# A change to a kernel

A Trainium2 kernel in Tile. Each change is traced through the code before it is run; then its result is given, and at the end why.

## The inputs

From the reference program:

~~~python
D_MODEL = 2048
BATCH = 1
SEQ = 256
DEPTH = 2
CHUNK = 64
PE_DIM = 256
EPS = 1e-6
RNN_WIDTH = 2048
RNN_BLOCKS = 16
RNN_BLOCK = 128
CONV_WIDTH = 4
LRU_C = 8.0
ATT_HEADS = 16
HEAD_DIM = 128
KV_HEADS = 4
ATT_WIDTH = 2048
KV_WIDTH = 512
IDX_HEADS = 16
IDX_DIM = 64
TOPK_MAX = 256
Q_BLOCK = 128
N_BUCKETS = 32
MAX_DISTANCE = 128
SG_CHUNK = 128
SG_GROUPS = 16
SG_GROUP = 128
SG_WIDTH = 2048
EVEN_SPLITS = (RNN_WIDTH, RNN_WIDTH, ATT_WIDTH, KV_WIDTH, KV_WIDTH, ATT_WIDTH, IDX_HEADS * IDX_DIM, IDX_DIM, IDX_HEADS)
EVEN_IN = 2 * RNN_WIDTH + 2 * ATT_WIDTH + 2 * KV_WIDTH + IDX_HEADS * IDX_DIM + IDX_DIM + IDX_HEADS
ODD_IN = 3 * SG_WIDTH
N_EVEN = (DEPTH + 1) // 2
N_ODD = DEPTH // 2
kernel_name = 'hybrid_rglru_dsa_sgu_trunk'
_first_inputs = setup_inputs
~~~

The reference program's inputs, by name, type and shape:

~~~text
x: float32 [1, 256, 2048]
p: float32 [2, 1, 256, 256]
norm_gain: float32 [2, 2048]
rel_bias: float32 [32, 16]
even_w_in: float32 [1, 2048, 10320]
conv_w: float32 [1, 4, 2048]
conv_b: float32 [1, 2048]
lru_w_r: float32 [1, 16, 128, 128]
lru_b_r: float32 [1, 16, 128]
lru_w_i: float32 [1, 16, 128, 128]
lru_b_i: float32 [1, 16, 128]
lru_lambda: float32 [1, 2048]
q_norm: float32 [1, 128]
k_norm: float32 [1, 128]
even_w_out: float32 [1, 4096, 2048]
odd_w_in: float32 [1, 2048, 6144]
sg_ln_g: float32 [1, 2048]
sg_ln_b: float32 [1, 2048]
sg_w_s: float32 [1, 16, 128, 128]
sg_b_s: float32 [1, 16, 128]
odd_w_out: float32 [1, 2048, 2048]
pe_w: float32 [2, 256, 2048]
pe_gate_norm: float32 [2, 2048]
pe_w_gate: float32 [2, 2048, 2048]
~~~

## The kernel

This version passes the check below. Parts that the changes do not touch are left out, as marked.

~~~python
from collections import deque
from contextlib import ExitStack
import concourse.bass as bass
import concourse.tile as tile
from concourse import mybir
from concourse._compat import with_exitstack
import concourse._compat as _compat
def _quiet(msg, *args, **kwargs):
    pass
_compat.warn_once_per_call_stack = _quiet
_compat.log.warn_once_per_call_stack = _quiet
bass.log.warn_once_per_call_stack = _quiet
F32 = mybir.dt.float32
F32R = mybir.dt.float32r
AF = mybir.ActivationFunctionType
OP = mybir.AluOpType
AX = mybir.AxisListType
PSUM = bass.MemoryType.PSUM
DRAM = bass.MemoryType.DRAM
T = 256
D = 2048
KT = 16
PAIRS = 8
H = 16
KV = 4
IH = 16
EPS = 1e-6
IDX_SCALE = (64 ** -0.5) * (16 ** -0.5)
NEG = -1e30
OUT_OF_RANGE = -3.0e38
TAKEN = -3.4e38
TAKEN_ABOVE = -3.39e38
GELU_C = 0.7978845608028654
GELU_A = 0.044715
C_NG = 0
C_PG = 32
C_CW = 64
C_CB = 128
C_BR = 144
C_BI = 160
C_LAM = 176
C_QN = 192
C_KN = 193
C_ALL = 194
N_BUCKET_COLS = 384
PAIRED = ('o',)
LOADS_AHEAD = 5
AHEAD = 3
class Kept(list):
    pass
class Chunk:
    def __init__(self, ap, cols, mm, half=False):
        self.ap, self.cols, self.mm, self.half = ap, cols, mm, half
        self.prev = self.next = self.raw = self.hl = None
        self.spawn = []
    def follows(self, prev):
        self.prev = prev
        if prev is not None:
            prev.next = self
class Trunk:
    def __init__(self, ctx, tc, a):
        self.tc, self.nc, self.a = tc, tc.nc, a
        pool = lambda name, bufs, **k: ctx.enter_context(tc.tile_pool(name=name, bufs=bufs, **k))
        self.const = pool("const", 1)
        self.small = pool("small", 4)
        self.wraw = pool("wraw", 14)
        self.whl = pool("whl", 5)
        self.buf = pool("buf", 52)
        self.ps = pool("ps", 8, space=PSUM)
        self.dram = pool("dram", 1, space=DRAM)
        self.chunks = []
        self.bg = []
        self.n = 0
        self.done = set()
    def name(self, s):
        self.n += 1
        return f"{s}{self.n}"
    def t(self, shape=(128, 512), dt=F32, name="t"):
        return self.buf.tile(list(shape), dt, tag="b", name=self.name(name))
    def sm(self, shape, name="s"):
        return self.small.tile(shape, F32, tag="s" + "x".join(map(str, shape)), name=self.name(name))
    def kept(self, shape, name="c"):
        return self.const.tile(list(shape), F32, name=self.name(name))
    def pa(self, name="pa"):
        return self.ps.tile([128, 512], F32, tag="a", name=self.name(name))
    def pg(self, name="pg"):
        return self.ps.tile([128, 512], F32, tag="a", name=self.name(name))
    def spawn(self, gen, delay=0):
        self.bg.append([delay, gen])
    def advance(self):
        for e in list(self.bg):
            if e[0] > 0:
                e[0] -= 1
                continue
            try:
                step = next(e[1])
                e[0] = (step or 1) - 1
            except StopIteration:
                self.bg.remove(e)
    def until(self, *keys):
        while not all(k in self.done for k in keys):
            yield
    def wl(self):
        i = self.wnext
        self.wnext += 1
        return [self.a["w"][i, :, o:o + 1024] for o in (0, 1024)]
    def issue_load(self, j):
        c = self.chunks[j]
        if c.prev is None:
            c.raw = self.wraw.tile([128, 1024], F32, tag="raw", name=self.name("raw"))
            self.nc.sync.dma_start(c.raw[:, :c.cols], c.ap)
    def issue_split(self, j):
        nc = self.nc
        c = self.chunks[j]
        raw = c.raw[:, :c.cols]
        hi = self.whl.tile([128, 1024], F32R, tag="hi", name=self.name("hi"))
        lo = self.whl.tile([128, 1024], F32R, tag="lo", name=self.name("lo"))
        nc.scalar.activation(hi[:, :c.cols], raw, AF.Copy)
        self.last_lo = nc.vector.tensor_tensor(lo[:, :c.cols], raw, hi[:, :c.cols].bitcast(F32), op=OP.subtract)
        c.hl = (hi, lo)
        if c.next is not None:
            c.next.raw = c.raw
            nc.gpsimd.dma_start(c.raw, c.next.ap, accum_op=OP.add)
    def feed(self, j, ahead=AHEAD):
        while self.next_split < len(self.chunks) and self.next_split <= j + ahead:
            while self.next_load < len(self.chunks) and self.next_load <= self.next_split + LOADS_AHEAD:
                self.issue_load(self.next_load)
                self.next_load += 1
            self.issue_split(self.next_split)
            self.next_split += 1
    def unit(self, aps, acts, post, n=512, nk=KT, bank=None, order=None):
        st = {}
        bank = bank or self.pg
        order = order or list(range(nk // 2))
        def mm(c):
            def f(hi, lo):
                if c == order[0]:
                    st["ps"] = [bank(), bank()]
                xs = acts()
                for t in range(2):
                    ts = slice(t * 128, (t + 1) * 128)
                    ps = st["ps"][t][:, :n]
                    for k in range(2):
# ... lines 144 to 146 left out
                        xh, xl = xh[:, kt % 2, ts], xl[:, kt % 2, ts]
                        self.nc.tensor.matmul(ps, xh, wh, start=(c == order[0] and k == 0), stop=False)
                        self.nc.tensor.matmul(ps, xh, wl, start=False, stop=False)
                        self.last_mm = self.nc.tensor.matmul(ps, xl, wh, start=False, stop=(c == order[-1] and k == 1))
                if c == order[-1]:
                    post(st["ps"])
            return f
        return [Chunk(aps[c], 2 * n, mm(c)) for c in order]
    def wunit(self, acts, post, order=None):
        return self.unit(sum((self.wl() for _ in range(4)), []), acts, post, order=order)
    def put(self, *lists):
        for x in lists:
            self.chunks += x
    def spair(self, p, acts, sums, post, order=(0, 1, 2, 3)):
        nc = self.nc
        blk = lambda b, c: self.a["w7"][p, b, c]
        st = {}
        x = lambda par, t: lambda j, i: acts()[j][i][:, par, t * 128:(t + 1) * 128]
        z = lambda n: lambda j, i: sums()[j][i][:, n]
        def first(b):
            if st.get(b) is None:
                st[b] = self.pg(b)
                return True
            return False
        def mm(b, a, c):
            def f(hi, lo):
                new = first(b)
                for k in range(2):
                    j = 2 * c + k
                    wh, wl = hi[:, k * 512:(k + 1) * 512], lo[:, k * 512:(k + 1) * 512]
                    ah, al = a(j, 0), a(j, 1)
                    nc.tensor.matmul(st[b], ah, wh, start=new and k == 0, stop=False, skip_group_check=True)
                    nc.tensor.matmul(st[b], al, wh, start=False, stop=False, skip_group_check=True)
                    self.last_mm = nc.tensor.matmul(st[b], ah, wl, start=False, stop=(c == order[3] and k == 1),
                                                    skip_group_check=True)
                if c == order[3]:
                    after[b].pop(0)()
            return f
        def z_p1():
            st["p1"] = self.t(name="p1")
            nc.scalar.activation(st["p1"], st["Z"], AF.Copy)
        def z_p2():
            st["c11"] = self.t(name="c11")
            nc.scalar.activation(st["c11"], st["Z"], AF.Copy)
        def v_p5():
            st["c22"] = self.t(name="c22")
            nc.vector.tensor_tensor(st["c22"], st["V"], st["p1"], op=OP.add)
        def u_p6():
            st["c12"] = self.t(name="c12")
            nc.vector.tensor_tensor(st["c12"], st["U"], st["p1"], op=OP.add)
        def v_p3():
            nc.vector.scalar_tensor_tensor(st["c12"], st["V"], -1.0, st["c12"], op0=OP.mult, op1=OP.subtract)
        def u_p7():
            nc.vector.scalar_tensor_tensor(st["c22"], st["U"], -1.0, st["c22"], op0=OP.mult, op1=OP.subtract)
            post[1](Kept([st["c12"], st["c22"]]))
        def u_p4():
            nc.vector.tensor_tensor(st["p1"], st["U"], st["p1"], op=OP.add)
            post[0](Kept([st["c11"], st["p1"]]))
        after = {"Z": [z_p1, z_p2], "V": [v_p5, v_p3], "U": [u_p6, u_p7, u_p4]}
        out, chains = [], {}
        for b, w, chain, a in (("Z", 0, 0, x(0, 0)), ("V", 1, 0, z(1)), ("Z", 2, 1, x(1, 0)), ("U", 3, 0, z(2)),
                               ("V", 3, 2, z(3)), ("U", 1, 2, z(0)), ("U", 2, 0, x(1, 1))):
            for i, c in enumerate(order):
                q = Chunk(blk(w, c), 1024, mm(b, a, c), half=i % 2 == 0)
                q.follows(chains.get((chain, c)))
                chains[chain, c] = q
                out.append(q)
        return out
    def zip(self, cs, pairs, tail=0, extra=((), ())):
        cs, ss = list(cs), []
        for i, p in enumerate(pairs):
            last = i + 1 == len(pairs)
            ss += p[0 if i == 0 else 4:20]
            ss += [None, *extra[0], *p[20:24], *extra[1]] if last and extra[0] else p[20:24]
            ss += ([None] * (2 if extra[1] else 3) if last else pairs[i + 1][:4]) + p[24:]
        n = len(ss) - ss.count(None)
        free = len(cs) - tail - ss.count(None)
        out, due = [], 0
        for q in ss:
            if q is None:
                out.append(cs.pop(0))
                continue
            out.append(q)
            due += free
            if due >= n:
                due -= n
                out.append(cs.pop(0))
        self.chunks += out + cs
    def sums(self, src, g):
        nc = self.nc
# ... lines 237 to 247 left out
    def split(self, src, gain=None, scale=None):
        nc = self.nc
        hi = self.t(src.shape, F32R, "xh")
        lo = self.t(src.shape, F32R, "xl")
        if gain is not None:
            for s in range(2):
                g = gain[:, s:s + 1]
                nc.scalar.activation(hi[:, s], src[:, s], AF.Copy, scale=g)
                nc.vector.scalar_tensor_tensor(lo[:, s], src[:, s], g, hi[:, s].bitcast(F32),
                                               op0=OP.mult, op1=OP.subtract)
        elif scale is not None:
            nc.scalar.activation(hi, src, AF.Copy, scale=scale)
            nc.vector.scalar_tensor_tensor(lo, src, scale, hi.bitcast(F32), op0=OP.mult, op1=OP.subtract)
        else:
            nc.scalar.activation(hi, src, AF.Copy)
            nc.vector.tensor_tensor(lo, src, hi.bitcast(F32), op=OP.subtract)
        return hi, lo
    def fm(self, a0, a1, name="fm"):
        pt = self.pa(name)
        with self.tc.issue_after(self.last_mm.ins):
            for k in range(2):
                for t, x in ((0, a0), (1, a1)):
                    self.nc.tensor.transpose(pt[:, k * T + t * 128:k * T + (t + 1) * 128],
                                             x[:, k * 128:(k + 1) * 128], self.ident)
        return pt.rearrange("p (a b) -> p a b", a=2)
    def rms(self, ss, key):
        nc = self.nc
        m = self.sm([128, 2])
        nc.vector.tensor_reduce(m, ss, axis=AX.X, op=OP.add)
        nc.vector.tensor_scalar(m, m, 1.0 / D, EPS, op0=OP.mult, op1=OP.add)
        r = self.kept([128, 4], "r" + key)
        nc.gpsimd.tensor_tensor(r[:, 0:2], m, self.mhalf[:, 0:2], op=OP.pow)
        nc.gpsimd.tensor_scalar(r[:, 2:4], r[:, 0:2], 0.5, None, op0=OP.mult)
        self.r[key] = r
        self.done.add("r" + key)
    def rt(self, key, t):
        return self.r[key][:, t:t + 1]
    def rth(self, key, t):
        return self.r[key][:, 2 + t:3 + t]
    def consts(self):
        nc, a = self.nc, self.a
        self.cols = self.kept([128, C_ALL], "cols")
        nc.sync.dma_start(self.cols, a["cols"])
        self.ident = self.kept([128, 128], "ident")
        nc.gpsimd.dma_start(self.ident, a["ident"])
        self.mhalf = self.kept([128, 8], "mhalf")
        nc.gpsimd.memset(self.mhalf, -0.5)
        warm = self.kept([128, 8], "warm")
        nc.scalar.activation(warm, self.mhalf, AF.Tanh)
        self.r = {}
    def bias_table(self):
        nc, a = self.nc, self.a
        rel = self.kept([32, H], "rel")
        nc.gpsimd.dma_start(rel, a["rel_bias"])
        oh = self.kept([32, N_BUCKET_COLS], "oh")
        nc.gpsimd.dma_start(oh, a["onehot"])
        yield 4
        ps = self.pa("bt")
        with self.tc.issue_after(self.last_mm.ins):
            nc.tensor.matmul(ps[:H, :N_BUCKET_COLS], rel, oh, start=True, stop=True)
        sb = self.t([H, N_BUCKET_COLS], name="bt")
        nc.scalar.activation(sb, ps[:H, :N_BUCKET_COLS], AF.Copy)
        bd = self.bias_d = self.dram.tile([H, 128, 512], F32, name="bias_d")
        yield
        nc.scalar.dma_start(bass.AP(tensor=bd.tensor, offset=bd.offset, ap=[[128 * 512, H], [513, 128], [1, 383]]),
                            sb[:, None, :383].to_broadcast([H, 128, 383]))
        self.done.add("bias")
    def lru_params(self):
        nc = self.nc
        lam = self.cols[:, C_LAM:C_LAM + 16]
        sm = lambda: self.kept([128, 16], "lp")
        ab, e, w, w2, acc, den = sm(), sm(), sm(), sm(), sm(), sm()
        self.sp2, self.spm4 = sm(), sm()
# ... lines 321 to 341 left out
    def idx_task(self, i, ps):
        nc = self.nc
        cp = lambda o, x: nc.scalar.activation(o, x, AF.Copy)
        if i == 0:
            self.iq = [[self.t(name="iq") for _ in range(2)] for _ in range(2)]
# ... lines 347 to 377 left out
    def iq_task(self, j):
# ... lines 379 to 386 left out
        for step in range(3):
# ... lines 388 to 397 left out
            if step < 2:
                ps = [self.pa("sc") for _ in range(2)]
                for c0, c1, q0 in ((0, 256, 128), (256, 384, 0)):
                    for b in (0, 64):
                        nc.tensor.matmul(ps[b // 64][:, c0:c1], iq[b:b + 64, step, q0:q0 + 128],
                                         self.ik[b:b + 64, 0:c1 - c0], start=True, stop=True)
                for i in range(2):
                    r = self.t([128, 384], name="rl")
                    nc.scalar.activation(r, ps[i][:, :384], AF.Relu)
                    rl.append((2 * step + i, r))
            if step == 1 and j < 3:
                self.spawn(self.iq_task(j + 1))
            yield 2
        if j == 3:
# ... lines 412 to 426 left out
    def evac(self, ps, key, name):
        out = []
        for t in range(2):
            x = ps[t] if isinstance(ps, Kept) else self.t(name=name)
            self.nc.scalar.activation(x, ps[t], AF.Copy, scale=self.rt(key, t))
            out.append(x)
        return out
    def head_sums(self, xs, ss):
        sq = self.t([128, 128], name="sq")
        for t in range(2):
            for h in range(4):
                x = xs[t][:, h * 128:(h + 1) * 128]
                self.nc.vector.scalar_tensor_tensor(sq, x, 1.0, x, op0=OP.mult, op1=OP.mult, accum_out=ss[:, t, h:h + 1])
    def flat(self, x):
        return x.rearrange("p a b -> p (a b)")
    def k_task(self, ps):
# ... lines 443 to 450 left out
        nc.vector.tensor_scalar(rk, ss, 1.0 / 128, EPS, op0=OP.mult, op1=OP.add)
        nc.gpsimd.tensor_tensor(self.flat(rk), self.flat(rk), self.mhalf, op=OP.pow)
        yield
        for t in range(2):
# ... lines 455 to 461 left out
        for p in range(2):
            pt = self.fm(ks[0][:, p * T:(p + 1) * T], ks[1][:, p * T:(p + 1) * T], "kt")
            kt = self.t([128, 2, T], name="kT")
            nc.scalar.activation(kt, pt, AF.Copy, scale=gg[:, 0:1])
            self.kT.append(kt)
        self.done.add("k")
    def v_task(self, ps):
        self.v = self.evac(ps, "x", "v")
        self.done.add("v")
        yield
    def q_task(self, g, ps):
# ... lines 473 to 478 left out
        nc.vector.tensor_scalar(rq, ss, 128 * EPS, None, op0=OP.add)
        nc.gpsimd.tensor_tensor(self.flat(rq), self.flat(rq), self.mhalf, op=OP.pow)
        self.rq[g] = rq
        qT = []
        for p in range(2):
            pt = self.fm(qs[0][:, p * T:(p + 1) * T], qs[1][:, p * T:(p + 1) * T], "qt")
            x = self.t([128, 2, T], name="qT")
            nc.scalar.activation(x, pt, AF.Copy)
            qT.append(x)
        yield
        yield from self.until("mask", "k", "v", "bias")
        for p in range(2):
            self.spawn(self.head_pair(g, p, qT[p]), 0)
            yield 5
    def head_pair(self, g, p, qT):
# ... lines 494 to 496 left out
        bd = self.bias_d
        nc.gpsimd.dma_start(bt, bass.AP(tensor=bd.tensor, offset=bd.offset + h0 * 128 * 512 + 127,
                                        ap=[[512, 128], [128 * 512, 2], [1, T]]))
        lg, bm, L, PT = [], [], [], []
        yield
        kT = self.kT[g // 2][:, g % 2]
        for h in range(2):
            b = self.t([128, 384], name="bm")
            nc.gpsimd.tensor_tensor(b[:, 0:256], bt[:, h], self.mb[:, 0:256], op=OP.add)
            nc.gpsimd.tensor_tensor(b[:, 256:384], bt[:, h, 128:256], self.mb[:, 256:384], op=OP.add)
            bm.append(b)
            ps = self.pa("lg")
            nc.tensor.matmul(ps[:, 0:256], qT[:, h, 128:256], kT, start=True, stop=True)
            nc.tensor.matmul(ps[:, 256:384], qT[:, h, 0:128], kT[:, 0:128], start=True, stop=True)
            lg.append(ps)
        yield
        parts = ((0, 256, 1), (256, 384, 0))
        mx = self.sm([128, 4])
        sm = self.sm([128, 4])
        for h in range(2):
            l = self.t([128, 384], name="L")
            for i, (c0, c1, t) in enumerate(parts):
                x = 2 * i + h
                nc.vector.scalar_tensor_tensor(l[:, c0:c1], lg[h][:, c0:c1], self.rq[g][:, t, 2 * p + h:2 * p + h + 1],
                                               bm[h][:, c0:c1], op0=OP.mult, op1=OP.add)
                nc.vector.tensor_reduce(mx[:, x:x + 1], l[:, c0:c1], axis=AX.X, op=OP.max, negate=True)
            L.append(l)
            yield
        for h in range(2):
            for i, (c0, c1, t) in enumerate(parts):
                x = 2 * i + h
                nc.scalar.activation(L[h][:, c0:c1], L[h][:, c0:c1], AF.Exp, bias=mx[:, x:x + 1],
# ... lines 529 to 534 left out
        for h in range(2):
            pt = self.pa("pt")
            for o, c in ((0, 256), (128, 0), (256, 128)):
                nc.tensor.transpose(pt[:, o:o + 128], L[h][:, c:c + 128], self.ident)
            x = self.t([128, 384], name="PT")
            nc.scalar.activation(x, pt[:, :384], AF.Copy)
            PT.append(x)
        yield
        po = self.pa("o")
        kv = slice(g * 128, (g + 1) * 128)
        for h in range(2):
            o0, o1 = h * 128, T + h * 128
            nc.tensor.matmul(po[:, o0:o0 + 128], PT[h][:, 0:128], self.v[0][:, kv], start=True, stop=True)
            nc.tensor.matmul(po[:, o1:o1 + 128], PT[h][:, 128:256], self.v[0][:, kv], start=True, stop=False)
            nc.tensor.matmul(po[:, o1:o1 + 128], PT[h][:, 256:384], self.v[1][:, kv], start=False, stop=True)
        yield from self.until(f"gb{g}")
        y = self.t(name="yb")
# ... lines 552 to 561 left out
    def gb_task(self, g, ps):
        nc = self.nc
        out = []
        for t in range(2):
            th = self.t(name="gb")
            nc.scalar.activation(th, ps[t], AF.Tanh, scale=self.rth("x", t))
            nc.vector.scalar_tensor_tensor(th, th, 1.0, ps[t], op0=OP.add, op1=OP.mult)
            out.append(th)
        self.sgb[g] = out
        self.done.add(f"gb{g}")
        yield
    def ga_task(self, c, ps):
# ... lines 574 to 576 left out
        for t in range(2):
            th = self.t(name="th")
            nc.scalar.activation(th, ps[t], AF.Tanh, scale=self.rth("x", t))
            nc.vector.scalar_tensor_tensor(th, th, 1.0, xs[t], op0=OP.add, op1=OP.mult)
            out.append(th)
        yield
        for p in range(2):
# ... lines 584 to 587 left out
    def xa_task(self, c, ps):
# ... lines 589 to 599 left out
        for a0, d, ti in st:
            nc.gpsimd.tensor_tensor(d, d, ti, op=OP.mult)
        yield 2
        for p, (a0, d, ti) in enumerate(st):
            j = 2 * c + p
            h = self.t([128, 2, T], name="hs")
            for s in range(2):
                nc.vector.tensor_tensor_scan(h[:, s], a0[:, s], d[:, s], 0.0, op0=OP.mult, op1=OP.add)
# ... lines 608 to 611 left out
    def lru_gates(self, j, xa, st, p):
        nc = self.nc
        col = lambda c: self.cols[:, c:c + 1]
        w = self.t([128, 4, 128], name="lw")
        nc.gpsimd.dma_start(w, self.a["lru_w"][j])
        xc = self.t([128, 2, T], name="xc")
        for s in range(2):
# ... lines 619 to 630 left out
        for gate, b in ((0, self.hbr), (1, self.hbi)):
            pg = self.pa("gate")
            x = self.t([128, 2, T], name="tg")
            for s in range(2):
                g, o = gate * 2 + s, pg[:, s * T:(s + 1) * T]
                nc.tensor.matmul(o, wh[:, g], xh[:, s], start=True, stop=False)
                nc.tensor.matmul(o, wh[:, g], xl[:, s], start=False, stop=False)
                nc.tensor.matmul(o, wl[:, g], xh[:, s], start=False, stop=True)
            for s in range(2):
                f = 2 * j + s
                nc.scalar.activation(x[:, s], pg[:, s * T:(s + 1) * T], AF.Tanh, bias=b[:, f:f + 1], scale=0.5)
            th.append(x)
        yield
        tr, ti = th
# ... lines 645 to 657 left out
    def squares(self, h, key, c, t):
        if key not in self.ss:
            self.ss[key] = self.kept([128, 2, 4], "ss")
            self.nss[key] = 0
        j = self.t(name="junk")
        self.nc.scalar.activation(j, h, AF.Square, accum_out=self.ss[key][:, t, c:c + 1])
    def to_acts(self, hs, c, key, gain_col):
        for p in range(2):
            j = 2 * c + p
            o = p * T
            g = self.cols[:, gain_col + 2 * j:gain_col + 2 * j + 2]
            pt = self.fm(hs[0][:, o:o + T], hs[1][:, o:o + T], "ht")
            self.hs.setdefault(key, {})[j] = self.split(pt, g)
            if key in PAIRED:
                self.spawn(self.sums_task(key, j, self.sums(pt, (g[:, 0:1], g[:, 1:2]))))
        for t in range(2):
            self.squares(hs[t], key, c, t)
        self.nss[key] += 1
        if self.nss[key] == 4:
            self.rms(self.ss[key], key)
    def sums_task(self, key, j, s):
        self.ssum.setdefault(key, {})[j] = self.split(s)
        yield
    def load_x(self, c, name="xr"):
        xs = []
        for t in range(2):
            x = self.t(name=name)
            self.nc.sync.dma_start(x, self.a["x"][t * 128:(t + 1) * 128, c * 512:(c + 1) * 512])
            xs.append(x)
        return xs
    def add_x_task(self, c, ps):
        xs = self.load_x(c)
        yield
        for t in range(2):
            self.nc.vector.tensor_tensor(xs[t], ps[t], xs[t], op=OP.add)
        self.h[c] = xs
    def park(self, c):
        hs = self.h.pop(c)
        for t in range(2):
            self.hd[c, t] = self.dram.tile([128, 512], F32, name=self.name("hd"))
            self.nc.sync.dma_start(self.hd[c, t], hs[t])
    def fetch(self, c):
        self.h[c] = []
        for t in range(2):
            h = self.t(name="hr")
            self.nc.sync.dma_start(h, self.hd[c, t])
            self.h[c].append(h)
    def add_h_task(self, c, layer, ps):
        if layer == 1:
            self.fetch(c)
            yield
        hs = self.h[c]
        for t in range(2):
            self.nc.vector.tensor_tensor(hs[t], ps[t], hs[t], op=OP.add)
        yield
        if layer == 1:
            self.park(c)
        self.to_acts(hs, c, f"g{layer}", C_PG + 16 * layer)
        yield
    def gate_task(self, c, layer, ps):
        nc = self.nc
        yield from self.until(f"rg{layer}")
        key = f"g{layer}"
        e = self.e.pop((layer, c))
        if layer == 1:
            self.fetch(c)
            yield
        hs = self.h[c]
        last = layer == 1 and c == 3
        step = 256 if last else 512
        for t in range(2):
            z = self.t(name="z")
            for o in range(0, 512, step):
                s = slice(o, o + step)
                nc.scalar.activation(z[:, s], ps[t][:, s], AF.Tanh, scale=self.rth(key, t))
                nc.vector.scalar_tensor_tensor(z[:, s], z[:, s], 1.0, e[t][:, s], op0=OP.add, op1=OP.mult)
                nc.vector.scalar_tensor_tensor(hs[t][:, s], z[:, s], 0.5, hs[t][:, s], op0=OP.mult, op1=OP.add)
                if layer == 1:
                    nc.sync.dma_start(self.a["out"][t * 128:(t + 1) * 128, c * 512 + o:c * 512 + o + step], hs[t][:, s])
        if layer == 0:
            self.park(c)
            yield 2
            self.to_acts(hs, c, "o", C_NG + 16)
        yield
    def load_p(self, layer):
        p = self.t([128, 2, T], name="p")
        self.nc.gpsimd.dma_start(p, self.a["pT"][layer])
        yield 2
        self.pT[layer] = {0: self.split(p)}
    def gelu2(self, xs):
        nc = self.nc
        ys = []
        for x in xs:
            y = self.t(name="ge")
            nc.scalar.activation(y, x, AF.Square)
            nc.vector.scalar_tensor_tensor(y, y, 1.0 / GELU_A, x, op0=OP.add, op1=OP.mult)
            ys.append(y)
            yield
        for x, y in zip(xs, ys):
            nc.scalar.activation(y, y, AF.Tanh, scale=GELU_C * GELU_A)
            nc.vector.scalar_tensor_tensor(x, y, 1.0, x, op0=OP.add, op1=OP.mult)
            yield
    def ov_task(self, c, ps):
        nc = self.nc
        yield from self.until("ro")
        if not self.st:
            self.st = [self.kept([128, 4, 6], "bn") for t in range(2)]
        vs = self.evac(ps, "o", "v")
        yield from self.gelu2(vs)
        for t in range(2):
            nc.vector.bn_stats(self.st[t][:, c], vs[t])
            self.ov[c, t] = vs[t]
        yield
        if len(self.ov) == 8:
            yield from self.ln()
        elif len(self.ov) == 4:
            self.load_ln(2)
            self.load_ln(3)
    def load_ln(self, c):
        self.lnp[c] = []
        for src in ("ln_g", "ln_b"):
            x = self.t(name=src)
            ap = self.a[src]
            self.nc.scalar.dma_start(x, bass.AP(tensor=ap.tensor, offset=ap.offset + c * 512, ap=[[0, 128], [1, 512]]))
            self.lnp[c].append(x)
    def ln(self):
        nc = self.nc
        mv, sc = [], []
        for t in range(2):
            m = self.sm([128, 2])
            nc.vector.bn_aggr(m, self.flat(self.st[t]))
            v = self.sm([128, 2])
            nc.vector.tensor_scalar(v[:, 0:1], m[:, 1:2], 0.25, EPS, op0=OP.mult, op1=OP.add)
            nc.gpsimd.tensor_tensor(v[:, 1:2], v[:, 0:1], self.mhalf[:, 0:1], op=OP.pow)
            nc.vector.tensor_scalar(v[:, 1:2], v[:, 1:2], 0.5, None, op0=OP.mult)
            mv.append(m)
            sc.append(v)
        yield
        for i, c in enumerate((2, 3, 0, 1)):
            g, b = self.lnp.pop(c)
            if i < 2:
                self.load_ln(i)
            yield
            for t in range(2):
                v = self.ov[c, t]
                nc.vector.scalar_tensor_tensor(v, v, mv[t][:, 0:1], g, op0=OP.subtract, op1=OP.mult)
                nc.vector.scalar_tensor_tensor(v, v, sc[t][:, 1:2], b, op0=OP.mult, op1=OP.add)
                yield
            self.done.add(f"vn{c}")
    def odd_params(self):
        nc, a = self.nc, self.a
        self.bs = self.kept([128, 16], "bs")
        nc.gpsimd.dma_start(self.bs, a["b_s"])
        self.ws = []
        for i in range(4):
            w = self.t([128, 4, 128], name="ws")
            nc.gpsimd.dma_start(w, a["wsT"][i])
            nc.gpsimd.memset(w[64:128, :, 0:64], 0.0)
            self.ws.append(w)
            yield
    def ou_task(self, c, ps):
        us = self.evac(ps, "o", "u")
        yield from self.gelu2(us)
        self.u[c] = us
        self.done.add(f"u{c}")
    def mix_task(self, c):
        nc = self.nc
        yield from self.until(f"vn{c}", f"u{c}")
        yield
        for t in range(2):
            pm = self.pa("mix")
            for i in range(4):
                s = slice(i * 128, (i + 1) * 128)
                nc.tensor.matmul(pm[:, s], self.ws[c][:, i], self.ov[c, t][:, s], start=True, stop=True)
            u = self.u[c][t]
            for i in range(4):
                s = slice(i * 128, (i + 1) * 128)
                g = 4 * c + i
                nc.vector.scalar_tensor_tensor(u[:, s], pm[:, s], self.bs[:, g:g + 1], u[:, s], op0=OP.add, op1=OP.mult)
            yield
        self.done.add(f"mix{c}")
    def og_task(self, c, ps):
        nc = self.nc
        ys = []
        yield from self.until(f"mix{c}")
        for t in range(2):
            y = self.t(name="og")
            nc.scalar.activation(y, ps[t], AF.Tanh, scale=self.rth("o", t))
            nc.vector.scalar_tensor_tensor(y, y, 1.0, ps[t], op0=OP.add, op1=OP.mult)
            nc.vector.scalar_tensor_tensor(y, y, self.rt("o", t), self.u[c][t], op0=OP.mult, op1=OP.mult)
            ys.append(y)
        yield 2
        for p in range(2):
            o = p * T
            yt = self.fm(ys[0][:, o:o + T], ys[1][:, o:o + T], "yt")
            self.y[2 * c + p] = self.split(yt, scale=0.25)
            if "y" in PAIRED:
                self.spawn(self.sums_task("y", 2 * c + p, self.sums(yt, (0.25, 0.25))))
        yield
    def post(self, task, *args, delay=0):
        return lambda ps: self.spawn(task(*args, ps), delay)
    def come(self, key):
        return ([4, 5, 6, 7, 2, 3, 0, 1], (2, 3, 1, 0)) if key in PAIRED else (list(range(8)), (0, 1, 2, 3))
    def stage(self, key, prev, p, acts, task, *args, before=None, lead=5, tail=0):
        pre = (lambda c: before(c)) if before else (lambda c: [])
        order, by4 = self.come(prev)
        if key not in PAIRED:
            for c in range(4):
                self.put(pre(c), self.wunit(acts, self.post(task, c, *args), order=order))
            return
        plain = sum((pre(c) + self.wunit(acts, self.post(task, c, *args), order=order) for c in (2, 3)), [])
        pair = self.spair(p, acts, lambda: self.ssum[key], [self.post(task, c, *args) for c in (0, 1)], order=by4)
        self.put(plain[:lead])
        self.zip(plain[lead:], [pair], tail, (pre(1), pre(0)))
    def gate_layer(self, layer, p, **kw):
        e = lambda c: self.unit([self.a["pe_w"][layer, c]], lambda: self.pT[layer],
                                lambda ps: self.e.__setitem__((layer, c), ps), nk=2, bank=self.pa)
        self.stage(f"g{layer}", "y" if layer else "", p, lambda: self.hs[f"g{layer}"], self.gate_task, layer, before=e, **kw)
    def program(self):
        nc, a = self.nc, self.a
        self.wnext = 0
        self.next_load = self.next_split = 0
        self.rq, self.sgb, self.yb, self.sga, self.ya, self.ss = {}, {}, {}, {}, {}, {}
        self.h, self.hs, self.pT, self.e, self.ov, self.u, self.y = {}, {}, {}, {}, {}, {}, {}
        self.nss = {}
        self.st, self.lnp = None, {}
        self.xs, self.ssum, self.hd = {}, {}, {}
        xs = lambda: self.xs
        for i in range(3):
            self.put(self.unit([a["idx_w"][i, :, o * 736:(o + 1) * 736] for o in range(8)], xs,
                               self.post(self.idx_task, i), n=368))
        wu = lambda acts, task, *args, **kw: self.put(self.wunit(acts, self.post(task, *args), **kw))
        wu(xs, self.k_task)
        wu(xs, self.v_task)
        for g in range(4):
            wu(xs, self.q_task, g)
            wu(xs, self.gb_task, g)
        for c in range(4):
            wu(xs, self.xa_task, c)
            wu(xs, self.ga_task, c)
        for c in range(4):
            wu(lambda: self.yb, self.add_x_task, c)
        for c in range(4):
            wu(lambda: self.ya, self.add_h_task, c, 0)
        self.chunks[-8].spawn.append(lambda: self.load_p(0))
        index = {k: i for i, k in enumerate(PAIRED)}
        self.gate_layer(0, index.get("g0"))
        by2, by4 = self.come("g0")
        hs, so = lambda: self.hs["o"], lambda: self.ssum["o"]
        plain = [self.wunit(hs, self.post(task, c), order=by2) for task in (self.ov_task, self.ou_task, self.og_task) for c in (2, 3)]
        pairs = [self.spair(len(PAIRED) + i - 1 if i else index["o"], hs, so, [self.post(task, 0), self.post(task, 1)],
                            order=by4)
                 for i, task in enumerate((self.ov_task, self.ou_task, self.og_task))]
        for c in range(4):
            plain[2][0].spawn.append(lambda c=c: self.mix_task(c))
        plain[2][0].spawn.append(self.odd_params)
        plain = sum(plain, [])
        self.put(plain[:4])
        self.zip(plain[4:], pairs)
        n = len(self.chunks)
        self.stage("y", "o", index.get("y"), lambda: self.y, self.add_h_task, 1)
        self.chunks[n + 8].spawn.append(lambda: self.load_p(1))
        self.gate_layer(1, index.get("g1"), tail=3)
        x = []
        def load_xt(j):
            t = self.t([128, 2, T], name="x")
            nc.sync.dma_start(t, a["xT"][:, 2 * j:2 * j + 2])
            x.append(t)
        with self.tc.manual_schedule():
            self.consts()
            self.issue_load(0)
            load_xt(0)
            self.issue_load(1)
            load_xt(1)
            self.issue_load(2)
            for j in range(2, PAIRS):
                load_xt(j)
            self.next_load = 3
            for j in range(PAIRS):
                g = self.cols[:, C_NG + 2 * j:C_NG + 2 * j + 2]
                if j in (0, 1, 3):
                    self.feed(-1, {0: 1, 1: 2, 3: 3}[j])
                self.xs[j] = self.split(x[j], g)
        def x_norm():
            for c in range(4):
                for t, v in enumerate(self.load_x(c, "xn")):
                    if t == 0:
                        self.squares(v, "x", c, t)
                    else:
                        nc.vector.scalar_tensor_tensor(v, v, 1.0, v, op0=OP.mult, op1=OP.mult,
                                                       accum_out=self.ss["x"][:, t, c:c + 1])
                yield
            self.rms(self.ss["x"], "x")
        self.spawn(x_norm(), 8)
        self.spawn(self.bias_table(), 8)
        for j in range(len(self.chunks)):
            if j == 96:
                with self.tc.issue_after(self.last_lo.ins):
                    self.lru_params()
            c = self.chunks[j]
            for mk in c.spawn:
                self.spawn(mk())
            self.feed(j)
            c.mm(*c.hl)
            if not c.half:
                self.advance()
        while self.bg:
            self.advance()
@with_exitstack
def trunk(ctx, tc, a):
    Trunk(ctx, tc, a).program()
def _buckets():
    import numpy as np
    large = ((8, 8), (12, 9), (16, 10), (23, 11), (32, 12), (46, 13), (64, 14), (91, 15))
    oh = np.zeros((32, N_BUCKET_COLS), np.float32)
    for m in range(N_BUCKET_COLS):
        rel = m - 255
        n = abs(rel)
        b = n if n < 8 else [v for lo, v in large if n >= lo][-1]
        oh[b + (16 if rel > 0 else 0), m] = 1.0
    return oh
def _layout(i):
    import numpy as np
    c = lambda v: np.ascontiguousarray(np.asarray(v))
    def tm(w):
        n = w.shape[1] // 512
        return w.reshape(4, 4, 128, n, 512).transpose(3, 0, 2, 1, 4).reshape(n * 4, 128, 2048)
    colsf = lambda v: np.asarray(v).reshape(-1, 128).T
    we = np.asarray(i["even_w_in"])[0]
    wo = np.asarray(i["even_w_out"])[0]
    od = np.asarray(i["odd_w_in"])[0]
    oo = np.asarray(i["odd_w_out"])[0]
    wg = np.asarray(i["pe_w_gate"])
    o = np.cumsum([0, 2048, 2048, 2048, 512, 512, 2048, 1024, 64, 16])
    xa, ga, q, k, v, gb, iq, ik, iw = (we[:, o[n]:o[n + 1]] for n in range(9))
    parts = [tm(k), tm(v)]
    for b in range(4):
        s = slice(512 * b, 512 * (b + 1))
        parts += [tm(q[:, s]), tm(gb[:, s])]
    for b in range(4):
        s = slice(512 * b, 512 * (b + 1))
        parts += [tm(xa[:, s]), tm(ga[:, s])]
    ov, ou, og = od[:, 2048:4096], od[:, :2048], od[:, 4096:]
    seven = lambda w: w[:, :1024].reshape(4, 2, 2, 128, 2, 512).transpose(2, 4, 0, 3, 1, 5).reshape(4, 4, 128, 1024)
    plain = lambda key, w: tm(w[:, 1024:] if key in PAIRED else w)
    parts += [tm(wo[2048:]), tm(wo[:2048]), plain("g0", wg[0]), plain("o", ov), plain("o", ou), plain("o", og),
              plain("y", oo), plain("g1", wg[1])]
    whole = {"g0": wg[0], "o": ov, "y": oo, "g1": wg[1]}
    w7 = np.stack([seven(whole[k]) for k in PAIRED] + [seven(ou), seven(og)])
    idx = np.concatenate([ik, iw, iq], axis=1).reshape(KT, 128, 3, 368).transpose(2, 1, 0, 3).reshape(3, 128, KT * 368)
    pe = np.asarray(i["pe_w"]).reshape(2, 2, 128, 4, 512).transpose(0, 3, 2, 1, 4).reshape(2, 4, 128, 1024)
    cols = np.concatenate([colsf(i["norm_gain"]), colsf(i["pe_gate_norm"]), colsf(np.asarray(i["conv_w"])[0]),
                           colsf(i["conv_b"]), colsf(i["lru_b_r"]), colsf(i["lru_b_i"]), colsf(i["lru_lambda"]),
                           colsf(i["q_norm"]), colsf(i["k_norm"])], axis=1)
    lw = np.stack([np.asarray(i["lru_w_r"])[0], np.asarray(i["lru_w_i"])[0]]).reshape(2, PAIRS, 2, 128, 128)
    lw = lw.transpose(1, 3, 0, 2, 4).reshape(PAIRS, 128, 4, 128)
    wsT = np.asarray(i["sg_w_s"])[0].reshape(4, 4, 128, 128).transpose(0, 3, 1, 2)
    return {
        "w": np.concatenate(parts, axis=0),
        "w7": c(w7),
        "idx_w": c(idx),
        "pe_w": c(pe),
        "cols": c(cols),
        "lru_w": c(lw),
        "wsT": c(wsT),
        "b_s": c(np.asarray(i["sg_b_s"])[0].T),
        "ln_g": c(np.asarray(i["sg_ln_g"])[0]),
        "ln_b": c(np.asarray(i["sg_ln_b"])[0]),
        "rel_bias": c(i["rel_bias"]),
        "x": c(np.asarray(i["x"])[0]),
        "xT": c(np.asarray(i["x"])[0].reshape(T, KT, 128).transpose(2, 1, 0)),
        "pT": c(np.asarray(i["p"])[:, 0].reshape(2, T, 2, 128).transpose(0, 3, 2, 1)),
        "ident": np.eye(128, dtype=np.float32),
        "onehot": _buckets(),
    }
def kernel(**inputs):
    import numpy as np
    import concourse.bacc as bacc
    from concourse.bass_utils import run_bass_kernel_spmd
    nc = bacc.Bacc("TRN2", target_bir_lowering=False, num_devices=1)
    arrays = _layout(inputs)
    a = {k: nc.dram_tensor("in_" + k, list(v.shape), F32, kind="ExternalInput").ap() for k, v in arrays.items()}
    a["out"] = nc.dram_tensor("out", [T, D], F32, kind="ExternalOutput").ap()
    with tile.TileContext(nc) as tc:
        trunk(tc, a)
    r = run_bass_kernel_spmd(nc, [{"in_" + k: v for k, v in arrays.items()}], core_ids=[0])
    return np.asarray(r.results[0]["out"]).reshape(1, T, D)
~~~

## The check

Each version is built for the chip and then run in the instruction-level simulator with its race detector on. The run must end, and the outputs must be finite and agree with the reference within bounds. A version can fail by a data race, a semaphore race, a deadlock, NaN or inf, wrong values, a read of memory that it has not written, or a refusal by the build. The simulator fills memory that was never written with NaN and refuses most reads of bytes that still belong to an earlier tile. Tile gives a tile its slot at its first write; tiles of one tag take their slots in the order in which the code first writes them, while other ready work may be reordered; a deadlock over slots is found when the kernel is built.

## Change 1, to the kernel above

~~~diff
--- before.py
+++ after.py
@@ -44,6 +44,7 @@
 C_ALL = 194
 N_BUCKET_COLS = 384
 PAIRED = ('o',)
+O_PAIRS = 3
 LOADS_AHEAD = 5
 AHEAD = 3
 class Kept(list):
@@ -710,7 +711,7 @@
         for t in range(2):
             self.nc.vector.tensor_tensor(hs[t], ps[t], hs[t], op=OP.add)
         yield
-        if layer == 1:
+        if layer == 1 and "g1" in PAIRED:
             self.park(c)
         self.to_acts(hs, c, f"g{layer}", C_PG + 16 * layer)
         yield
@@ -719,7 +720,7 @@
         yield from self.until(f"rg{layer}")
         key = f"g{layer}"
         e = self.e.pop((layer, c))
-        if layer == 1:
+        if layer == 1 and "g1" in PAIRED:
             self.fetch(c)
             yield
         hs = self.h[c]
@@ -770,15 +771,12 @@
         yield
         if len(self.ov) == 8:
             yield from self.ln()
-        elif len(self.ov) == 4:
-            self.load_ln(2)
-            self.load_ln(3)
     def load_ln(self, c):
         self.lnp[c] = []
         for src in ("ln_g", "ln_b"):
             x = self.t(name=src)
             ap = self.a[src]
-            self.nc.scalar.dma_start(x, bass.AP(tensor=ap.tensor, offset=ap.offset + c * 512, ap=[[0, 128], [1, 512]]))
+            self.nc.gpsimd.dma_start(x, bass.AP(tensor=ap.tensor, offset=ap.offset + c * 512, ap=[[0, 128], [1, 512]]))
             self.lnp[c].append(x)
     def ln(self):
         nc = self.nc
@@ -795,8 +793,6 @@
         yield
         for i, c in enumerate((2, 3, 0, 1)):
             g, b = self.lnp.pop(c)
-            if i < 2:
-                self.load_ln(i)
             yield
             for t in range(2):
                 v = self.ov[c, t]
@@ -806,6 +802,9 @@
             self.done.add(f"vn{c}")
     def odd_params(self):
         nc, a = self.nc, self.a
+        for c in (2, 3, 0, 1):
+            self.load_ln(c)
+            yield 3
         self.bs = self.kept([128, 16], "bs")
         nc.gpsimd.dma_start(self.bs, a["b_s"])
         self.ws = []
@@ -901,21 +900,23 @@
             wu(lambda: self.ya, self.add_h_task, c, 0)
         self.chunks[-8].spawn.append(lambda: self.load_p(0))
         index = {k: i for i, k in enumerate(PAIRED)}
+        mark = len(self.chunks)
         self.gate_layer(0, index.get("g0"))
         by2, by4 = self.come("g0")
+        self.chunks[mark + 18].spawn.append(self.odd_params)
         hs, so = lambda: self.hs["o"], lambda: self.ssum["o"]
-        plain = [self.wunit(hs, self.post(task, c), order=by2) for task in (self.ov_task, self.ou_task, self.og_task) for c in (2, 3)]
+        tasks = (self.ov_task, self.ou_task, self.og_task)
+        plain = [self.wunit(hs, self.post(task, c), order=by2)
+                 for i, task in enumerate(tasks) for c in range(2 if i < O_PAIRS else 0, 4)]
         pairs = [self.spair(len(PAIRED) + i - 1 if i else index["o"], hs, so, [self.post(task, 0), self.post(task, 1)],
-                            order=by4)
-                 for i, task in enumerate((self.ov_task, self.ou_task, self.og_task))]
+                            order=by4) for i, task in enumerate(tasks[:O_PAIRS])]
         for c in range(4):
             plain[2][0].spawn.append(lambda c=c: self.mix_task(c))
-        plain[2][0].spawn.append(self.odd_params)
         plain = sum(plain, [])
         self.put(plain[:4])
-        self.zip(plain[4:], pairs)
+        self.zip(plain[4:], pairs, tail=3 if O_PAIRS == 3 else 10)
         n = len(self.chunks)
-        self.stage("y", "o", index.get("y"), lambda: self.y, self.add_h_task, 1)
+        self.stage("y", "o" if O_PAIRS == 3 else "", index.get("y"), lambda: self.y, self.add_h_task, 1)
         self.chunks[n + 8].spawn.append(lambda: self.load_p(1))
         self.gate_layer(1, index.get("g1"), tail=3)
         x = []
@@ -1000,10 +1001,10 @@
     ov, ou, og = od[:, 2048:4096], od[:, :2048], od[:, 4096:]
     seven = lambda w: w[:, :1024].reshape(4, 2, 2, 128, 2, 512).transpose(2, 4, 0, 3, 1, 5).reshape(4, 4, 128, 1024)
     plain = lambda key, w: tm(w[:, 1024:] if key in PAIRED else w)
-    parts += [tm(wo[2048:]), tm(wo[:2048]), plain("g0", wg[0]), plain("o", ov), plain("o", ou), plain("o", og),
+    parts += [tm(wo[2048:]), tm(wo[:2048]), plain("g0", wg[0]), plain("o", ov), plain("o", ou), tm(og[:, 1024:] if O_PAIRS == 3 else og),
               plain("y", oo), plain("g1", wg[1])]
     whole = {"g0": wg[0], "o": ov, "y": oo, "g1": wg[1]}
-    w7 = np.stack([seven(whole[k]) for k in PAIRED] + [seven(ou), seven(og)])
+    w7 = np.stack([seven(whole[k]) for k in PAIRED] + [seven(w) for w in (ou, og)[:O_PAIRS - 1]])
     idx = np.concatenate([ik, iw, iq], axis=1).reshape(KT, 128, 3, 368).transpose(2, 1, 0, 3).reshape(3, 128, KT * 368)
     pe = np.asarray(i["pe_w"]).reshape(2, 2, 128, 4, 512).transpose(0, 3, 2, 1, 4).reshape(2, 4, 128, 1024)
     cols = np.concatenate([colsf(i["norm_gain"]), colsf(i["pe_gate_norm"]), colsf(np.asarray(i["conv_w"])[0]),
~~~

### Trace

**1. The diff, hunk by hunk.**
- `O_PAIRS = 3`: a new constant.
- `add_h_task`, `gate_task`: `park` and `fetch` in layer 1 now depend on `"g1" in PAIRED`, which is false. This touches `self.h`, `self.hd` and tag "b".
- `ov_task`: the loads of LN columns 2 and 3 at `len(self.ov) == 4` go.
- `load_ln`: the DMA moves from the scalar queue to gpsimd.
- `ln`: the loads of columns 0 and 1 after a pop go.
- `odd_params`: all four `load_ln` calls, `yield 3` apart, now precede `bs` and `ws`.
- `program`: `odd_params` is spawned at `mark + 18` of gate layer 0; `plain` and `pairs` are cut by `O_PAIRS`; `tail` is 3; `come` gets a conditional key.
- `_layout`: the `og` columns and the `w7` stack follow `O_PAIRS`.

**2. Do the indices still match?** With `O_PAIRS` = 3, `range(2 if i < 3 else 0, 4)` gives c = 2, 3 for each task, so `plain` still holds six units in the order ov2, ov3, ou2, ou3, og2, og3. `tasks[:3]` gives three pairs. `(ou, og)[:2]` gives the same two stacks, so `w7` has 3 entries and the pair indices are 0, 1, 2. `tm(og[:, 1024:])` equals the old `tm(w[:, 1024:] if key in PAIRED else w)` for "o". `"o" if O_PAIRS == 3` is "o". Weights and order are unchanged.

**3. Does `tail=3` drop or duplicate chunks?** `ss` holds 3 × 28 = 84 chunks and 3 Nones. `cs` has 48 − 4 = 44, so `free` = 44 − 3 − 3 = 38. Each step adds 38 to `due` and pops at 84, giving 38 pops, plus 3 for the Nones, and `out + cs` appends the last 3. All 44 are issued once.

**4. Does layer 1 find its residual without park?** `add_h_task` still runs `if layer == 1: self.fetch(c)`, which sets `self.h[c]`; `gate_task` then reads `self.h[c]`. The park in layer 0 stays, so `self.hd` exists for the fetch. `to_acts` reads `hs` and the gate writes it later, under Tile's tracking. Eight slots stay live there with y's 16 and g1's 16, which is 40 before temporaries; this lies after the odd layer.

**5. Is the gpsimd load legal, and are the names ready?** `load_ln` reads DRAM with a zero-step source and writes a [128,512] F32 tile; a source may repeat, and no cast is involved. `self.lnp = {}` is set before the spawn. `ln` pops 2, 3, 0, 1, all of which `odd_params` has stored. The data side is sound.

**6. When do the new tiles take slots?** "g0" is not paired, so each column gives one `e` chunk (nk = 2) and eight plain chunks: 36 in all. Chunk `mark + 18` is column 2's `e`. None of these is `half`, so every chunk advances. Counted from there, `load_ln` runs at advances 0, 3, 6 and 9; `bs` and the first `ws` at 12; the other `ws` at 13, 14 and 15. Only 18 chunks remain in the gate layer, so before the odd layer begins 8 LN tiles and 4 `ws` tiles have been written into tag "b". Formerly `ws` came at ou2's start, and only 4 LN tiles preceded `ln`.

**7. Does tag "b" have room?** The pool is `self.buf = pool("buf", 52)` and every `self.t` uses `tag="b"`. Live tiles in the odd layer:
- `self.hs["o"]`: 8 pairs j, each `split` makes `hi` and `lo`: 16.
- `self.ssum["o"]`: `sums_task` splits once per j: 16. The body of `sums` is partly left out, but `split` takes one "b" slot for each of its two tiles whatever the shape.

That gives 32. The last readers are the og units (`acts()`) and the og pair (`x` and `z`), at the end of the layer.
- LN gains and biases: 4 × 2 = 8, read only in `ln`.
- `ws`: 4, read only in `mix_task`, which waits on `vn{c}`.

Standing total: 32 + 8 + 4 = 44, leaving 8.

**8. What must be written before `ln` can release anything?** `ln` runs only at `len(self.ov) == 8`. The ov results are 4 evacuated tiles (c = 2, 3) and the pair's `p1`, `c11`, `c22`, `c12`; `evac` works in place on a `Kept`. These are 8 tiles, all live into `ln` and `mix_task`. 44 + 8 = 52: the pool is full.

Each `ov_task` also runs `gelu2`, whose `y = self.t(name="ge")` takes one slot per half. The last column's `y` is needed before its `bn_stats`, hence before `ln`.

**9. Are all 8 ov tiles really live when the last `ge` is needed?** In `zip`, `ss` runs pair 0's first 24 chunks, 4 chunks of pair 1, then pair 0's last 4. U's second pass ends at element 24 and posts c = 1; its third ends at element 32 and posts c = 0. By element 32 about 32 × 38 / 84 = 14 plain chunks have been popped, 18 with the first four, so ov2 and ov3 (16 chunks) have ended as well. Thus c = 0 starts its gelu last, with all eight ov tiles written. Pair 1's Z pass has also run `z_p1`, which writes another `p1`, at elements 25–28, before c = 0's `ge`. Demand is then 52 + 1 + 2 = 55.

**10. Can reordering free a slot?** Candidates are each class of live tile:
- LN tiles wait for `bn_aggr`, which needs the last column's `bn_stats`, which needs `ge`.
- `ws` and the ov tiles wait for `ln`.
- `hs["o"]` and `ssum["o"]` wait for the ou and og matmuls. Those need PSUM from the 8 banks of tag "a"; ou's banks are released by `evac` or by the pair's `t()` tiles, which are new "b" tiles queued in code order behind the blocked one. With two banks per plain unit and three per pair, og cannot finish without ou's evacuation.

Every release depends on a write that needs a slot. The cycle closes.

**11. Does the same count fit the old code?** There LN holds 4 tiles until the first pop, so 32 + 8 + 4 + 4 = 48, with the early `p1`, a further pair tile and two `ge` reaching about 52. The count agrees with a pool of 52 that is only just enough, and the 4 extra LN tiles exceed it.

**12. Is the gate layer itself an earlier stop?** Near its end: g0 16, o columns 0–2 24, one `h` column 2, LN 8, `ws` 4, in all 54. Here the g0 matmuls need no new slot and release 16, so this can be a delay rather than a cycle. It is not needed for the verdict.

**13. Weighing.** Weights, indices and residual handling hold. The slot shortage of steps 7–10 holds for any ready order, because the 52 tiles are pinned before the last `ge` by data dependences, by the 8 PSUM banks and by the code order of first writes in tag "b". It would be met while the kernel is built, as a deadlock over slots of tag "b".

Verdict before the run: it deadlocks (chance of passing: 6 in 100).

### Result

The version deadlocked.

~~~text
DeadlockException: Deadlock detected!
Tile ge1661_7811 (needed by I-7812, InstActivation from kernel.py::753) is waiting for a slot of tag 'b' of pool 'buf' (bufs=52); all of that tag's slots are held by c111591_7463, c121612_7560, c221571_7385, ln_b1400_6641, ln_b1429_6751, ln_b1440_6809, ln_b1457_6881, ln_g1399_6639, ln_g1428_6749, ln_g1439_6807, ln_g1456_6879, p11553_7300, v1579_7417, v1580_7419, v1659_7807, v1660_7809, ws1486_6991, ws1490_7012, ws1494_7033, ws1498_7054, xh1353_6435, xh1358_6454, xh1368_6491, xh1370_6495, xh1407_6668, xh1412_6687, xh1421_6723, xh1423_6727, xh1464_6908, xh1469_6927, xh1478_6963, xh1480_6967, xh1 [cut]
Tile raw1762_8297 (needed by I-8298, InstDMACopy from kernel.py::112) is waiting for a slot of tag 'raw' of pool 'wraw' (bufs=14); all of that tag's slots are held by raw1622_7618, raw1628_7643, raw1631_7661, raw1637_7685, raw1715_8071, raw1718_8084, raw1722_8101, raw1725_8121, raw1729_8135, raw1732_8148, raw1737_8179, raw1748_8230, raw1754_8258, raw1759_8282.
Tile hi1735_8169 (needed by I-8171, InstActivation from kernel.py::119) is waiting for a slot of tag 'hi' of pool 'whl' (bufs=5); all of that tag's slots are held by hi1697_7979, hi1699_7989, hi1705_8023, hi1707_8033, hi1733_8150.
If the tiles on a line above must be live at the same time, raise bufs= for their tag or give some of them another tag.
  line 1042, in kernel: with tile.TileContext(nc) as tc:
~~~

## Trying a fix

Steps 7 to 9 found this. `ge1661_7811` is their last-column `ge`. The 52 holders of tag "b" include eight `ln_g`/`ln_b` tiles, four `ws` and eight ov tiles before the cut. Only two LN columns may stand before `ln`; the other two must follow its pops.

~~~diff
--- before.py
+++ after.py
@@ -794,4 +794,6 @@
         for i, c in enumerate((2, 3, 0, 1)):
             g, b = self.lnp.pop(c)
+            if i < 2:
+                self.load_ln(i)
             yield
             for t in range(2):
@@ -803,5 +805,5 @@
     def odd_params(self):
         nc, a = self.nc, self.a
-        for c in (2, 3, 0, 1):
+        for c in (2, 3):
             self.load_ln(c)
             yield 3
~~~

Standing tiles fall from 44 to 40; with eight ov tiles, the next pair's `p1` and two `ge` that makes 51 of 52. The loads inside `ln` can wait, because columns 2 and 3 release their four LN tiles without a new slot. The early loads, `ws` and the gpsimd queue stay. The remaining risk is a later peak, with the ou pair's tiles beside `ln`, or in layer 1, where `h` now stays live; both counts seem to fit. Chance of passing: 80 in 100.

The patched version passed the check.

The run confirms that staging LN cures the fault for the check; the patched version was not run on a chip. It gives up the early loads of columns 0 and 1. Writing `ws` later is another place, untested. "`ge1661_7811` is their last-column `ge`" is false: following `v1660_7809`, it is c = 3's, before c = 0's. "Only two LN columns may stand before `ln`" is unproven; no run tried three.

## Why change 1 failed

The deciding rule is that a slot is freed only after its tile's last access, for the tiles counted here a read; it shows in the code and the message. Before the change, `load_ln(2)` and `load_ln(3)` in `ov_task`, and a further `load_ln(i)` only after each of the first two pops in `ln`, kept columns 0 and 1 out of the tag until `ln` could release the others. The `raw` and `hi` lines are likely a consequence of the stalled ov and ou work.

On a chip. The build stops while the instructions are being ordered, so no program exists and nothing reaches a chip.

The trace in hindsight. Steps 7, 8 and 10 decided it: 44 standing tiles, 8 ov tiles, and no release before `ln`.

Step 9 mistakes the stopping point: "Demand is then 52 + 1 + 2 = 55". The message shows 52 held and a 53rd wanted. ov3 ends with the 12th pop, after element 27 (38 × 27 = 1026 ≥ 1008), before pair 1's Z pass ends at element 28. So ov3's `ge` blocks first, with 52 slots already held.

Step 11's "about 52" for the old code was loose; the passing run shows only that the old demand fits. Step 12's doubt is settled: the build got past the gate layer. Step 7's use of `sums` leaned on partly omitted lines.

To carry over. When loads into a shared tag are hoisted ahead of a phase, count every tile pinned until that phase's last prerequisite, at each first write before it, against `bufs`.
